# A change to a kernel

A Trainium2 kernel in raw Bass. Each change is traced through the code before it is run; then its result is given, and at the end why.

## The inputs

From the reference program:

~~~python
D_MODEL = 1024
BATCH = 1
SEQ = 256
DEPTH = 1
N_MIXERS = 2
MLSTM_HEADS = 4
MLSTM_DK = 128
MLSTM_DV = D_MODEL // MLSTM_HEADS
MLSTM_CHUNK = 128
QK_WIDTH = MLSTM_HEADS * MLSTM_DK
V_WIDTH = MLSTM_HEADS * MLSTM_DV
N_GATE_COLS = 4 * MLSTM_HEADS
MLSTM_IN_WIDTH = 2 * QK_WIDTH + 2 * V_WIDTH + N_GATE_COLS
FORGET_BIAS = 3.0
POOL_WINDOWS = (2, 4, 8, 16)
POOL_GROUPS = len(POOL_WINDOWS)
POOL_GROUP_WIDTH = D_MODEL // POOL_GROUPS
D_FF = 4 * D_MODEL
PLE_DIM = 256
N_MLSTM_LAYERS = (DEPTH + N_MIXERS - 1) // N_MIXERS
N_POOL_LAYERS = DEPTH // N_MIXERS
EPS = 1e-6
CHUNK = 64
Q_BLOCK = 128
FOX_HEADS = 8
FOX_HEAD_DIM = 64
FOX_WIDTH = FOX_HEADS * FOX_HEAD_DIM
RWKV_HEADS = 8
RWKV_HEAD_DIM = 64
RWKV_WIDTH = RWKV_HEADS * RWKV_HEAD_DIM
W_LORA = 64
A_LORA = 64
G_LORA = 128
GN_EPS = 64e-5
PEER_HEADS = 8
PEER_N_KEYS = 128
PEER_N_EXPERTS = PEER_N_KEYS * PEER_N_KEYS
PEER_HALF = 128
PEER_TOPK = 16
PEER_TOKEN_BLOCK = 128
DN_ALPHA = (2 * DEPTH) ** 0.25
LN_EPS = 1e-5
def setup_inputs(seed=0):
    out = dict(first_inputs(seed))
    for name, value in second_inputs(seed + 1).items():
        if name != "x":
            out[name + "_2"] = value
    return out
def setup_inputs(seed=0):
    import zlib
    import numpy as np
    out = dict(_drawn_inputs(seed))
    spreads = {}
    factors = {'norm_ple': 5.877,
     'ple_gate_b': 26.945,
     'fox_f_bias_2': 38.144,
     'rwkv_w2_2': 8.0,
     'rwkv_k_k_2': 37.732,
     'rwkv_k_a_2': 3.901,
     'rwkv_ln_g_2': 4.872,
     'rwkv_ln_b_2': 33.527,
     'ln1_b_2': 3.963,
     'ln2_b_2': 5.682}
    for name, (base, spread) in spreads.items():
        noise = np.random.default_rng([zlib.crc32(name.encode()), seed]).standard_normal(out[name].shape)
        drawn = base * np.exp(spread * noise) if base else spread * noise
        out[name] = __import__('jax').numpy.asarray(drawn.astype(out[name].dtype))
    for name, factor in factors.items():
        out[name] = (out[name] * factor).astype(out[name].dtype)
    return out
~~~

## The kernel

This version passes the check below. Parts that the changes do not touch are left out, as marked.

~~~python
from contextlib import ExitStack
import concourse.bass as bass
from concourse import mybir
ALU = mybir.AluOpType
ACT = mybir.ActivationFunctionType
F32 = mybir.dt.float32
F32R = mybir.dt.float32r
BF16 = mybir.dt.bfloat16
U32 = mybir.dt.uint32
AX_X = mybir.AxisListType.X
P = 128
S = 256
NT = S // P
D = 1024
KC = D // P
# ... lines 16 to 37 left out
FIRST = {}
_at = 0
for _name, _n in COUNTS:
    FIRST[_name] = _at
    _at += _n
N_ITEMS = _at
RING = 4
# ... lines 45 to 51 left out
T_MIX, T_HEADS, T_MLP, T_PLE, T_X1, T_MERGED, T_X2 = range(7)
GATE_BANK = [6, 4, 6, 6]
# ... lines 54 to 72 left out
def bass_blocks(nc, weights, x_in, p_in, vec_in, rows_in, gate_w_in, lora_in, mb_in, fb_in, out, rest_dram, x2_dram):
    with ExitStack() as ctx:
        base = 16512
        slab = ctx.enter_context(nc.sbuf_tensor("slab", [P, 53208], F32))
# ... lines 77 to 84 stand in the diff
        C0 = 73728
        iota_f = at("iota_f", [P, P], F32, C0)
        ST = at("ST", [P, P], F32, C0 + 512)
        ident = at("ident", [P, P], F32, C0 + 1024)
# ... lines 89 to 97 left out
        A0 = 81664
# ... lines 99 to 137 left out
        YH = at("YH", [P, KC, S], F32R, A0 + 104448)
        YL = at("YL", [P, KC, S], F32R, A0 + 73728)
        nfin = at("nfin", [P, D], F32, A0 + 100352)
        FWH = at("FWH", [P, KC, 8], F32R, M0 + 15488)
        FWL = at("FWL", [P, KC, 8], F32R, M0 + 15744)
# ... lines 143 to 166 left out
        BP = at("BP", [P, 4, S], F32, A0 + 69632)
        rn8 = at("rn8", [RH, S], F32, A0 + 69632)
        T = [at(f"T{k}", [P, 4, S], F32, A0 + 57344 + 4096 * k) for k in range(8)]
        GG = at("GG", [P, 4, S], F32, A0 + 104448)
# ... lines 171 to 176 stand in the diff
        inv["X"] = MINV
        UNITS = NCH * NPAIR // 2
        HU = UNITS // 2
        def product_of(half, h2, crossed):
# ... lines 181 to 192 left out
        R0 = A0 + 65536
        QH = at("QH", [P, 4, S], F32R, R0)
        QL = at("QL", [P, 4, S], F32R, R0 + 4096)
        KK = at("KK", [P, 2, 2, D], F32R, R0 + 16384)
# ... lines 197 to 202 stand in the diff
        bv = at("bv", [P, NT, PH, TOPK], F32, R0 + 9216)
        be = at("be", [P, NT, PH, TOPK], F32, R0 + 10240)
        bp = at("bp", [P, PH, TOPK], U32, R0 + 3584)
        bai = at("bai", [P, PH, TOPK], U32, R0 + 4096)
        bbi = at("bbi", [P, PH, TOPK], U32, R0 + 4608)
        baf = at("baf", [P, PH, TOPK], F32, R0 + 5120)
        bbf = at("bbf", [P, PH, TOPK], F32, R0 + 5632)
        ijg = at("ijg", [P, NT, 3, P], F32, R0 + 6144)
# ... lines 211 to 217 left out
        PS = ctx.enter_context(nc.psum_tensor("PS", [P, 8, 512], F32))
        iota_ps = PS[:, 3, S:S + P]
        sems = {}
        def sem(name):
            if name not in sems:
                sems[name] = ctx.enter_context(nc.semaphore(name))
            return sems[name]
        w_landed = [sem(f"w_landed{i}") for i in range(RING)]
        w_hi, w_lo, w_used = sem("w_hi"), sem("w_lo"), sem("w_used")
# ... lines 227 to 229 left out
        def four(bank):
            return PS[:, bank:bank + 2, :].rearrange("p b (a s) -> p (b a) s", a=2)
# ... lines 232 to 237 left out
        def w1_bank(m):
            return (4, 5, 2, 3)[m % 4]
# ... lines 240 to 258 left out
        def _(sp):
# ... lines 260 to 266 left out
            with sp.Fori(1, N_ITEMS // RING) as i:
                for slot in range(RING):
                    n = i * RING
                    sp.wait_ge(w_lo, n + (slot + 1 - RING))
                    sp.dma_start(RAW[:, slot, :], weights[bass.ds(n + slot, 1)].rearrange("a p d -> p (a d)")).then_inc(w_landed[slot], 16)
            for n in range(full, N_ITEMS):
                sp.wait_ge(w_lo, n + 1 - RING)
# ... lines 274 to 281 left out
        def _(pool):
            made = sem("pool_made")
            count = [0]
            def link(ins):
                count[0] += 1
                ins.then_inc(made, 1)
                pool.wait_ge(made, count[0])
# ... lines 289 to 301 left out
            def split_low(n, slot):
                pool.wait_ge(w_hi, n + 1)
                nc.gpsimd.tensor_tensor(WL[:, slot, :], RAW[:, slot, :], plain(WH[:, slot, :]),
                                        ALU.subtract).then_inc(w_lo, 1)
# ... lines 306 to 336 left out
            for n in range(keys * RING, (keys + 1) * RING):
                pool.wait_ge(w_hi, n + 1)
                nc.gpsimd.tensor_tensor(low_of(n), RAW[:, n % RING, :], plain(high_of(n)), ALU.subtract).then_inc(w_lo, 1)
# ... lines 340 to 346 left out
        def _(act):
            A = nc.scalar.activation
            feed_at = [0]
            def split_high(n, slot, used=None):
                act.wait_ge(w_landed[slot], landed_value(n))
                if used is not None:
                    act.wait_ge(w_used, used)
                nc.scalar.copy(high_of(n), RAW[:, slot, :]).then_inc(w_hi, 1)
            def landed_value(n):
                return 16 * (n // RING + 1)
            def feed(last):
                while feed_at[0] <= min(last + RING - 1, N_ITEMS - 1):
                    n = feed_at[0]
                    keys = FIRST["keys"] <= n < FIRST["keys"] + 2
                    split_high(n, n % RING, n + 1 - RING if n >= RING and not keys else None)
                    feed_at[0] += 1
            def used(n):
                feed(n)
                act.wait_ge(w_used, n + 1)
# ... lines 366 to 386 left out
            first, second = range(4), range(4, KC)
# ... lines 388 to 391 left out
            nc.scalar.copy(FWH[:, :, :], gw[:, :, 16:24]).then_inc(sem("gwh_ready"), 1)
# ... lines 393 to 426 left out
            for e in range(2 * MH):
# ... lines 428 to 437 left out
                feed(FIRST["o"] + e)
                if e == 3:
                    used(FIRST["o"] + 3)
                    for t in range(NT):
                        last = nc.scalar.copy(og[:, t, 0:512], PS[:, 2 + t, :])
# ... lines 443 to 451 left out
            used(FIRST["o"] + 7)
# ... lines 453 to 457 left out
            feed(FIRST["mix_out"])
            head_squares(3)
            head_root(slice(3, 4), 4)
            evac_high(T_HEADS, "head_norm", second, YH)
            feed(FIRST["mix_out"] + 5)
            sumsq(1, 0, lambda t: act.wait_ge(sem("h_half"), 1))
            evac_high(T_MLP, "norm_mlp", first)
            feed(FIRST["mix_out"] + 7)
            sumsq(1, 1, lambda t: act.wait_ge(sem("h_half"), 2))
            evac_high(T_MLP, "norm_mlp", second)
            root(ST[:, 18:20], ST[:, 18:20], 5)
            def z_high(m):
# ... lines 470 to 482 stand in the diff
                        sem("pth_ready"), 1)
            z_high(31)
            feed(FIRST["w2"] + 18)
            sumsq(2, 0, lambda t: act.wait_ge(sem("h_half"), 3))
            evac_high(T_PLE, "norm_ple", first, YH)
            feed(FIRST["w2"] + 31)
            sumsq(2, 1, lambda t: act.wait_ge(sem("h_half"), 4))
            evac_high(T_PLE, "norm_ple", second, YH)
            root(ST[:, 20:22], ST[:, 20:22], 6)
            def embedding_gate(g):
                feed(FIRST["ple_gate"] + 4 * g + 3)
# ... lines 494 to 499 left out
            feed(FIRST["ple_gate"] + 6)
# ... lines 501 to 506 left out
            evac_high(T_X1, "norm_final", second)
            def times_mu(m):
                feed(FIRST["rwkv"] + m)
# ... lines 510 to 518 left out
            for m in range(RW_CHUNKS):
# ... lines 520 to 538 left out
                if m == 7:
# ... lines 540 to 543 left out
                    last.then_inc(sem("scaled_ready"), 1)
# ... lines 545 to 553 left out
            for h2 in range(2):
                rows = slice(64 * h2, 64 * h2 + 64)
                last = nc.scalar.copy(part(VZ[rows], 1 - h2), chunked(SH[rows, V_AT:V_AT + 4, :]))
            last.then_inc(sem("vz_ready"), 1)
            def by_token(n):
                act.wait_ge(sem("tok_mm"), n + 1)
                dst = UV[:, n] if n < NCH else BKT[:, n - NCH]
                nc.scalar.copy(dst.rearrange("p q n -> p (q n)"), PS[:, 7, :]).then_inc(sem("tok_ready"), 1)
            for m in range(8):
                feed(FIRST["fox_qk"] + m)
                if m:
                    by_token(m - 1)
                if m == 2:
                    act.wait_ge(sem("bk_ready"), 1)
                    for c in range(4):
                        last = A(four(0)[:, c, :], SH[:, R_AT + c, :], ACT.Copy, scale=col("r_k", c))
                    last.then_inc(sem("scaled_ready"), 1)
                if m == 7:
# ... lines 572 to 578 stand in the diff
            by_token(7)
            feed(FIRST["fox_v"])
            act.wait_ge(sem("fr_ready"), 1)
            A(fr[:, 1, :], fr[:, 0, :], ACT.Abs).then_inc(sem("log_act"), 1)
            act.wait_ge(sem("log_act"), 4)
# ... lines 584 to 586 left out
            feed(FIRST["fox_v"] + 3)
            def gate_out(g):
                used(FIRST["gates"] + 4 * g + 3)
# ... lines 590 to 601 left out
            def f_pt(h):
# ... lines 603 to 605 left out
                nc.scalar.copy(fpt[:, h % 2, :], PS[:, 4, 0:384]).then_inc(sem("fpt_ready"), 1)
            for k, (_, _, dst, adds, _) in enumerate(INVERSE):
                feed(FIRST["gates"] + (2 + sum(GATE_PARTS[:k])) // 2)
# ... lines 609 to 620 left out
            def yf_high(half):
                act.wait_ge(sem("fo_mm"), 4 * half + 4)
                nc.scalar.copy(YFH[:, 2 * half:2 * half + 2, :].rearrange("p c s -> p (c s)"), PS[:, 5, :]).then_inc(
# ... lines 624 to 658 left out
            for b in range(2):
                act.wait_ge(sem("yr_ready"), b + 1)
                nc.scalar.copy(YRH[:, 2 * b:2 * b + 2, :].rearrange("p c s -> p (c s)"), PS[:, 2 + b, :]).then_inc(
                    sem("yrh_ready"), 1)
            feed(FIRST["p_rwkv"] + 3)
            act.wait_ge(w_used, FIRST["p_rwkv"])
# ... lines 665 to 667 left out
            feed(FIRST["w_o"] + 1)
            evac_high(T_MERGED, None, range(4, KC))
            feed(FIRST["w_o"] + 4)
            def layer_norm(k, ms_val):
                root_table()
                for t in range(NT):
                    if k == 0 and t:
                        feed(FIRST["w_o"] + 6)
                        tile_high(0)
                        feed(FIRST["w_o"] + 7)
# ... lines 678 to 682 left out
                if k == 0:
                    feed(FIRST["keys"] + 1)
                    tile_high(1)
            def tile_high(t):
                tokens = slice(t * P, (t + 1) * P)
                for b in range(4):
                    act.wait_ge(sem("tr_ready"), 4 * (T_X2 + t) + b + 1)
                    nc.scalar.copy(XH[:, 2 * b:2 * b + 2, tokens], tile_pair(t, b)).then_inc(
# ... lines 691 to 694 left out
            def list_parts(l):
                return PS[:, l % 4, :].rearrange("p (t a k) -> p t a k", t=NT, a=2)
            def list_rest(l):
                act.wait_ge(sem("sc_mm"), 2 * NCH + l + 1)
# ... lines 699 to 707 stand in the diff
            act.wait_ge(sem("list_out"), LISTS)
            act.wait_ge(sem("consts_ready"), 3)
            nc.scalar.copy(iota_ps, iota_f[:, :])
            U0 = FIRST["u"]
            feed(U0)
            assert feed_at[0] == U0 + RING
            def u_evac(i, half):
                act.wait_ge(w_used, U0 + 4 * i + 2 * half + 2)
# ... lines 716 to 722 left out
            def rest_high(i, c, first=False):
# ... lines 724 to 726 left out
                nc.scalar.copy(stage[:, c // 2, :, 4 * (c % 2):4 * (c % 2) + 4],
# ... lines 728 to 749 left out
            def split_high_dyn(first, rel, c):
                slot = (first + c) % RING
                act.wait_ge(w_landed[slot], 16 * ((first + c) // RING + 1) + 4 * (rel - c))
                act.wait_ge(w_used, rel + (first + 1 - RING))
                nc.scalar.copy(WH[:, slot, :], RAW[:, slot, :]).then_inc(w_hi, 1)
# ... lines 755 to 764 left out
            nc.scalar.copy(GH[:, :], PS[:, 3, 0:S]).then_inc(sem("ijgT_ready"), 1)
# ... lines 766 to 774 left out
            act.wait_ge(w_used, FIRST["v_table"])
# ... lines 776 to 778 left out
            def c_high(j, slot, first=False):
                if not first:
                    act.wait_ge(w_used, j + (V0 + 1 - RING))
# ... lines 782 to 813 left out
        def _(pe):
            mm = nc.tensor.matmul
# ... lines 816 to 824 left out
            first, second = range(4), range(4, KC)
# ... lines 826 to 832 left out
            def activations(r):
                return lambda k: wait("xl_ready", KC * r + k + 1)
            def split(pairs, dst, start, stop):
                for k, (a, b) in enumerate(pairs):
                    last = mm(dst, a, b, start=start and k == 0, stop=stop and k == len(pairs) - 1)
                return last
            def form_a(first, groups, per_group, xh, xl, bank=lambda g: 2 * (g % 2), free=None, ready=None, behind=None):
                n = first
                for g in range(groups):
                    if free:
                        free(g)
                    for i in range(per_group):
                        if ready and g == 0:
                            ready(i)
                        pe.wait_ge(w_lo, n + 1)
                        for kk in range(2):
                            k = 2 * i + kk
                            wh = WH[:, n % RING, kk * 512:(kk + 1) * 512]
                            wl = WL[:, n % RING, kk * 512:(kk + 1) * 512]
                            for t in range(NT):
                                h, l = xh[:, k, t * P:(t + 1) * P], xl[:, k, t * P:(t + 1) * P]
                                last = split([(h, wh), (h, wl), (l, wh)], PS[:, bank(g) + t, :],
                                             k == 0, k == 2 * per_group - 1)
                        last.then_inc(w_used, 1)
# ... lines 857 to 859 left out
            def item_b(n, dst, chunks=range(KC), ready=None):
                pe.wait_ge(w_lo, n + 1)
                for k in chunks:
                    if ready:
                        ready(k // 2 * 2 + 1)
                    wh, wl = WH[:, n % RING, k * P:(k + 1) * P], WL[:, n % RING, k * P:(k + 1) * P]
# ... lines 866 to 875 stand in the diff
            def small_gates(dst, wh, wl, ready=None):
                for k in range(KC):
                    if ready:
                        ready(k)
                    last = split([(wh[:, k], XH[:, k, :]), (wh[:, k], XL[:, k, :]), (wl[:, k], XH[:, k, :])], dst,
                                 k == 0, k == KC - 1)
                return last
            wait("consts_ready", 1)
            transposes(T_MIX, H, "x_landed0", 16, chunks=first)
            transposes(T_MIX, H, "x_landed1", 16, chunks=second)
            small_gates(PS[0:16, 3, 0:S], GWH[:, :, 0:16], GWL[:, :, 0:16], ready=activations(T_MIX)).then_inc(
                sem("gates_mm"), 1)
            def gate_rows(m):
                wait("qk_out", m - 3)
                if m == 1:
                    roots_as_row(0, 0)
                if m == 3:
                    wait("grow_ready", 1)
                    for c in range(4):
                        last = mm(PS[0:MH, 1 + c // 2, (c % 2) * S:(c % 2 + 1) * S], ident[0:16, 4 * c:4 * c + 4],
                                  grow[:, :], start=True, stop=True)
                    last.then_inc(sem("grow_mm"), 1)
            form_b(FIRST["qk"], 8, lambda m: PS[:, 4 + m % 4, 0:S], gate_rows)
            form_a(FIRST["v"], 2, 4, XH, XL, bank=lambda g: 2 * g, free=lambda g: wait("gr_ready", 1) if g == 0 else None)
            def output_gate(e):
# ... lines 901 to 905 left out
                pe.wait_ge(w_lo, n + 1)
                for kk in range(2):
                    k = 2 * (e % 4) + kk
                    wh, wl = WH[:, n % RING, kk * 512:(kk + 1) * 512], WL[:, n % RING, kk * 512:(kk + 1) * 512]
# ... lines 910 to 912 left out
                last.then_inc(w_used, 1)
            wait("m_ready", 1)
            wait("emt_ready", 1)
            wait("qk_out", 8)
# ... lines 917 to 924 left out
            def scores(h):
# ... lines 926 to 933 left out
                for part_ in range(2):
                    last = mm(PS[:, 6 + h % 2, :], sel4[:, h, :], GRS[:, 2 * part_:2 * part_ + 2, :], start=part_ == 0,
                              stop=part_ == 1)
                last.then_inc(sem("mb_mm"), 1)
            def numerators(e):
# ... lines 939 to 942 left out
                for t in range(NT):
                    sources = range(0, t + 1) if d == 0 else range(t, NT)
                    for sb in sources:
                        last = mm(PS[:, t, 0:MDV + 1], SM[:, e % 2, sb, t * P:(t + 1) * P],
                                  v1[:, sb, h, :], start=(sb == sources[0]), stop=(sb == sources[-1]))
                last.then_inc(sem("num_mm"), 1)
            def head_transposes(heads, value):
                transposes(T_HEADS, XS, "xs_ready", value, chunks=range(2 * heads[0], 2 * heads[-1] + 2))
# ... lines 951 to 962 left out
                else:
                    head_transposes([0, 1], 1)
                numerators(e)
            head_transposes([2], 2)
# ... lines 967 to 983 stand in the diff
                    wait("params_landed", 48)
                    for c in range(2):
                        for t in range(NT):
# ... lines 987 to 993 stand in the diff
            form_a(FIRST["ple"], 1, 1, PTH, PTL)
            transposes(T_PLE, H, "h_half", 4, second)
            form_a(FIRST["ple"] + 1, 1, 1, PTH, PTL, bank=lambda g: 2)
            form_a(FIRST["ple_gate"], 2, 4, YH, YL, bank=lambda g: 4 + 2 * g,
                   ready=lambda i: activations(T_PLE)(2 * i + 1),
# ... lines 999 to 1001 left out
            parts(x1_items, x1_place, first, T_X1)
            transposes(T_X1, H, "h_half", 8, second)
            parts(x1_items[:1], x1_place, second, T_X1)
            roots_as_row(3, 1)
            parts(x1_items[1:], x1_place, second, T_X1)
# ... lines 1007 to 1011 left out
            def second_item(i):
                evacuated_item(2 if i == 3 else i - 3)
                item_b(FIRST["rwkv"] + i, PS[:, second_bank(i), 0:S])
            def decay_and_rate():
# ... lines 1016 to 1018 left out
                for c in range(4):
                    mm(four(0)[:, c, :], lora[0:64, 0, c * P:(c + 1) * P], LT[0:64, 0, :], start=True, stop=True)
                    last = mm(four(2)[:, c, :], lora[64:128, 0, c * P:(c + 1) * P], LT[64:128, 0, :], start=True,
                              stop=True)
                last.then_inc(sem("lora_mm"), 1)
            def key_sums():
                wait("kksq_ready", 4)
                wait("consts_ready", 3)
                for c in range(NPAIR):
                    last = mm(PS[0:RH, 7, 0:S], head_of[:, c, :], kk2[:, c, :], start=(c == 0), stop=(c == NPAIR - 1))
# ... lines 1029 to 1087 left out
            def gate_part(j):
                g, n, k = j // 8, FIRST["gates"] + j // 2, j % 8
                bank = GATE_BANK[g]
                if k == 0:
                    wait(*[("fr_ready", 1), ("fv_ready", 1), ("gate_out", 1), ("gate_out", 3)][g])
                if k % 2 == 0:
                    pe.wait_ge(w_lo, n + 1)
                at_ = (k % 2) * 512
                wh, wl = WH[:, n % RING, at_:at_ + 512], WL[:, n % RING, at_:at_ + 512]
# ... lines 1097 to 1099 left out
                if k % 2:
                    last.then_inc(w_used, 1)
# ... lines 1102 to 1211 left out
            def fox_item(c):
                n = FIRST["p_fox"] + c
                pe.wait_ge(w_lo, n + 1)
                for kk in range(2):
                    k = 2 * (c % 2) + kk
                    wh = WH[:, n % RING, kk * 512:(kk + 1) * 512]
                    wl = WL[:, n % RING, kk * 512:(kk + 1) * 512]
# ... lines 1219 to 1221 left out
                last.then_inc(w_used, 1)
            wait("yt_ready", NCH)
            for b in range(2):
                mm(PS[:, b, :], blk_ones[:, :], YT[:, 2 * b:2 * b + 2, :], start=True, stop=True).then_inc(
# ... lines 1226 to 1228 left out
            for b in range(2):
                wait("ysq_ready", b + 1)
                mm(PS[:, 2 + b, :], blk_ones[:, :], T[0][:, 2 * b:2 * b + 2, :], start=True, stop=True).then_inc(
# ... lines 1232 to 1236 left out
            def item_a(n, i, xh, xl, bank, start, stop, tiles=range(NT)):
                pe.wait_ge(w_lo, n + 1)
                for kk in range(2):
                    k = 2 * i + kk
                    wh = WH[:, n % RING, kk * 512:(kk + 1) * 512]
                    wl = WL[:, n % RING, kk * 512:(kk + 1) * 512]
# ... lines 1243 to 1247 left out
            for g in range(2):
                for i in range(2):
                    wait("yrl_ready", i + 1)
                    item_a(FIRST["p_rwkv"] + 2 * g + i, i, YRH, YRL, 2 * g, i == 0, i == 1).then_inc(w_used, 1)
                    if (g, i) == (1, 0):
                        transposes(T_MERGED, XS, "xs_ready", 4, chunks=range(4))
            for j in range(4):
                g, i = W_O_ORDER[j] // 4, W_O_ORDER[j] % 4
                activations(T_MERGED)(2 * i + 1)
                item_a(FIRST["w_o"] + j, i, XH, XL, 2 * g, i == 0, False).then_inc(w_used, 1)
                if j == 1:
                    transposes(T_MERGED, XS, "xs_ready", 5, chunks=range(4, KC))
            for t in range(NT):
                for j in range(4, 8):
                    g, i = W_O_ORDER[j] // 4, W_O_ORDER[j] % 4
                    activations(T_MERGED)(2 * i + 1)
                    last = item_a(FIRST["w_o"] + j, i, XH, XL, 2 * g, False, i == 3, [t])
                    if t == NT - 1:
                        last.then_inc(w_used, 1 if j < 7 else 3)
                if t == 0:
                    last.then_inc(sem("tile_done"), 1)
            for t in range(NT):
                for c in range(KC):
# ... lines 1271 to 1274 left out
            def list_scores(l):
                pe.wait_ge(w_lo, FIRST["keys"] + 2)
# ... lines 1277 to 1279 left out
                for t in range(NT):
                    h, lo = QH[:, l % 4, t * P:(t + 1) * P], QL[:, l % 4, t * P:(t + 1) * P]
                    dst = PS[:, l % 4, t * 2 * NK:(t + 1) * 2 * NK]
                    mm(dst.rearrange("p (a k) -> p a k", a=2), h, keys, start=True, stop=False)
                    last = mm(dst[:, 0:NK], lo, keys[:, 0, :], start=False, stop=True)
# ... lines 1285 to 1291 stand in the diff
            U0 = FIRST["u"]
            def gates_of(i, c, first=False):
                if not first:
                    pe.wait_ge(sem("gated"), 4 * i + (c - 1))
                elif c >= 2:
                    pe.wait_ge(sem("gated"), c - 1)
                for g in range(2):
                    pe.wait_ge(sem("hot_low"), 8 * i + (2 * c + g + 1))
                    for a in range(2):
                        last = mm(PS[:, 4 + 2 * (c % 2) + g, a * 2 * NK:(a + 1) * 2 * NK], hot_i[:, g, a, :],
                                  hot_j[:, g, a, :, :], start=True, stop=True)
                    last.then_inc(sem("hot_used"), 1)
            def u_body(i, gates=False, first=False):
                for c in range(4):
# ... lines 1306 to 1308 left out
                    pe.wait_ge(w_lo, 4 * i + (U0 + c + 1))
                    for k in range(KC):
                        wh, wl = WH[:, slot, k * P:(k + 1) * P], WL[:, slot, k * P:(k + 1) * P]
                        last = split([(wh, XH[:, k, :]), (wh, XL[:, k, :]), (wl, XH[:, k, :])],
                                     PS[:, c // 2, (c % 2) * S:(c % 2 + 1) * S], k == 0, k == KC - 1)
                    last.then_inc(w_used, 1)
# ... lines 1315 to 1334 left out
            def v_item(j, c, start=False, stop=False, tiles=range(NT)):
                slot = (V0 + c) % RING
                pe.wait_ge(w_lo, j + (V0 + 1))
                pe.wait_ge(sem("cl_ready"), j + 1)
                for t in tiles:
                    h, l = CH[:, c, t * P:(t + 1) * P], CL[:, c, t * P:(t + 1) * P]
                    for half in range(2):
                        wh = WH[:, slot, half * 512:(half + 1) * 512]
                        wl = WL[:, slot, half * 512:(half + 1) * 512]
                        last = split([(h, wh), (h, wl), (l, wh)], PS[:, 2 * t + half, :], start, stop)
                return last
            for c in range(4):
                v_item(c, c, start=(c == 0)).then_inc(w_used, 1)
            with pe.Fori(1, NK // 4 - 1) as i:
                for c in range(4):
                    v_item(4 * i + c, c).then_inc(w_used, 1)
# ... lines 1351 to 1355 left out
        def _(dve):
# ... lines 1357 to 1359 left out
            def link(ins):
                steps[0] += 1
                ins.then_inc(step, 1)
                dve.wait_ge(step, steps[0])
            def wait(name, value):
                if value > 0:
                    dve.wait_ge(sem(name), value)
            def used(n):
                dve.wait_ge(w_used, n + 1)
            def mean_eps(dst, src, scale, eps):
                V.tensor_scalar(dst, src, scale, eps, ALU.mult, ALU.add).then_inc(sem("ms_ready"), 1)
            def root_mean(r):
# ... lines 1372 to 1375 left out
                V.scalar_tensor_tensor(rs, ST[:, 8 + 2 * r:10 + 2 * r], 1.0 / D, rs, ALU.mult, ALU.add).then_inc(
# ... lines 1377 to 1382 left out
            first, second = range(4), range(4, KC)
# ... lines 1384 to 1400 left out
            def qk_copy(m):
                used(FIRST["qk"] + m)
                V.tensor_tensor(qkT[:, m, :], PS[:, 4 + m % 4, 0:S], RB[:, :], ALU.mult).then_inc(sem("qk_out"), 1)
# ... lines 1404 to 1456 left out
            def finish(e):
# ... lines 1458 to 1469 left out
                both = ST[:, 44 + 2 * (e % 2):46 + 2 * (e % 2)]
# ... lines 1471 to 1509 left out
            low_half(T_HEADS, "head_norm", second, YH, YL)
            def add_to_h(at_, per_group, alpha=None, half=None, bank=lambda g: 2 * (g % 2), groups=range(2)):
                for g in groups:
                    used(at_ + per_group * (g + 1) - 1)
                    for t in range(NT):
                        k = slice(g * 512, (g + 1) * 512)
                        src = PS[:, bank(g) + t, :]
                        if alpha is None:
                            last = V.tensor_tensor(H[:, t, k], H[:, t, k], src, ALU.add)
                        else:
                            sums = ST[:, 80 + 2 * g + t:81 + 2 * g + t]
                            last = V.scalar_tensor_tensor(H[:, t, k], H[:, t, k], alpha[:, t:t + 1], src, ALU.mult, ALU.add,
                                                          accum_out=sums)
                    last.then_inc(sem("h_sum" if half is None else half), 1)
            add_to_h(FIRST["mix_out"], 4, half="h_half", bank=lambda g: 2 - 2 * g, groups=[0])
            low_half(T_MLP, "norm_mlp", first)
            add_to_h(FIRST["mix_out"], 4, half="h_half", bank=lambda g: 2 - 2 * g, groups=[1])
            low_half(T_MLP, "norm_mlp", second)
            root_mean(1)
            root_row(1, 2, 1)
            def z_low(m):
                wait("zh_ready", m + 1)
                V.tensor_tensor(ZL[:, m, :], ZF[:, m % 4, :], plain(ZH[:, m, :]), ALU.subtract).then_inc(
# ... lines 1533 to 1538 stand in the diff
                if m >= 1:
                    z_low(m - 1)
                if m == 8:
                    wait("pth_ready", 1)
                    V.tensor_tensor(PTL[:, :, :], PS[:, 0, :].rearrange("p (c s) -> p c s", c=2), plain(PTH[:, :, :]),
# ... lines 1544 to 1555 left out
            low_half(T_PLE, "norm_ple", second, YH, YL)
# ... lines 1557 to 1563 left out
            def embedding(g):
                used(FIRST["ple_gate"] + 4 * g + 3)
                k = slice(g * 512, (g + 1) * 512)
                for t in range(NT):
                    z = PS[:, 4 + 2 * g + t, :]
                    V.scalar_tensor_tensor(z, z, ST[:, 20 + t:21 + t], brow[:, k], ALU.mult, ALU.add).then_inc(
                        sem("rescaled"), 1)
                for t in range(NT):
                    wait("sgp_out", 2 * g + t + 1)
                    link(V.tensor_tensor(PS[:, 2 * g + t, :], PS[:, 2 * g + t, :], SGP[:, t, k], ALU.mult))
                    V.tensor_tensor(H[:, t, k], H[:, t, k], PS[:, 2 * g + t, :], ALU.add).then_inc(sem("h_half"), 1)
# ... lines 1575 to 1585 left out
            def shift(m):
                wait("z_ready", m + 1)
                V.scalar_tensor_tensor(SH[:, m, :], PS[:, second_bank(m), 0:S], ST[:, 48 + m:49 + m], Z[:, m % 4, 0:S],
                                       ALU.mult, ALU.add).then_inc(sem("sh_ready"), 1)
# ... lines 1590 to 1614 left out
            V.tensor_tensor_scan(flat(cum[:, :, :]), resets[:, :], PS[:, 0:2, :].rearrange("p b n -> p (b n)"), 0.0,
                                 ALU.mult, ALU.add).then_inc(sem("cum_ready"), 1)
# ... lines 1617 to 1624 left out
            wait("scaled_ready", 1)
# ... lines 1626 to 1668 left out
            def inverse_inputs(half):
                wait("inv_parts", 8 * half + 8)
                units = slice(UNITS * half, UNITS * half + UNITS)
                V.tensor_tensor(MINV[:, units, :], inv["P0"][:, units, :],
                                eye[:, :].unsqueeze(1).broadcast_to([P, UNITS, CH_T]), ALU.add).then_inc(sem("inv_in"), 1)
# ... lines 1674 to 1679 left out
            for n in range(8):
# ... lines 1681 to 1683 left out
                if n == 2:
                    wait("scaled_ready", 2)
# ... lines 1686 to 1695 left out
            V.tensor_scalar(fr[:, 0, :], fr[:, 0, :], fbias[:, 0:1], None, ALU.add).then_inc(sem("fr_ready"), 1)
# ... lines 1697 to 1753 left out
            def next_state(c):
                wait("su_mm", c + 1)
                sums = PS[:, 2, :].rearrange("p (q n) -> p q n", n=P)
                if c:
                    link(V.tensor_tensor(sums, S2[:, :, :], sums, ALU.add))
# ... lines 1759 to 1776 left out
                    f_norm(h + 1)
            two = lambda x, b: flat(x[:, 2 * b:2 * b + 2, :])
            yf_low(1)
            for b in range(2):
# ... lines 1781 to 1787 stand in the diff
                wait("rstd_ready", b + 1)
                rstd = PS[:, 2 + b, :]
                link(V.tensor_tensor(rstd, two(YC, b), rstd, ALU.mult))
                for c in (2 * b, 2 * b + 1):
                    piece = PS[:, 2 + b, (c % 2) * S:(c % 2 + 1) * S]
                    ins = V.scalar_tensor_tensor(piece, piece, col("ln_g", c), BON[:, c, :], ALU.mult, ALU.add)
# ... lines 1794 to 1803 left out
            for g in range(2):
                used(FIRST["p_fox"] + 2 * g + 1)
# ... lines 1806 to 1810 left out
            for g in range(2):
                used(FIRST["p_rwkv"] + 2 * g + 1)
# ... lines 1813 to 1817 left out
                for t in range(NT):
                    last = V.tensor_tensor(XS[:, t, k], XS[:, t, k], PS[:, 2 * g + t, :], ALU.add)
                last.then_inc(sem("xs_ready"), 1)
                low_half(T_MERGED, None, range(4 * g, 4 * g + 4))
            def layer_norm(k, t, banks, alpha, gain, shift, landed, ready):
# ... lines 1823 to 1825 left out
                for g in range(2):
                    last = V.scalar_tensor_tensor(H[:, t, halves[g]], H[:, t, halves[g]], alpha, PS[:, banks[g], :],
                                                  ALU.mult, ALU.add, accum_out=ST[:, 80 + 2 * t + g:81 + 2 * t + g])
                link(last)
                link(V.tensor_tensor(m, ST[:, 80 + 2 * t:81 + 2 * t], ST[:, 81 + 2 * t:82 + 2 * t], ALU.add))
# ... lines 1831 to 1833 left out
                V.scalar_tensor_tensor(XS[:, t, :], H[:, t, :], m, gain[:, :], ALU.add, ALU.mult)
# ... lines 1835 to 1838 left out
                for part_ in halves:
                    V.scalar_tensor_tensor(H[:, t, part_], XS[:, t, part_], r, shift[:, part_], ALU.mult,
                                           ALU.add).then_inc(sem(ready), 1)
            def tile_low(t):
                tokens = slice(t * P, (t + 1) * P)
                for b in range(4):
                    wait("xh_ready", 8 * T_X2 + 4 * t + b + 1)
                    V.scalar_tensor_tensor(XL[:, 2 * b:2 * b + 2, tokens], tile_pair(t, b), 1.0,
                                           plain(XH[:, 2 * b:2 * b + 2, tokens]), ALU.mult,
                                           ALU.subtract).then_inc(sem("xl_ready"), 1)
            for t in range(NT):
                if t == 0:
                    wait("tile_done", 1)
                else:
                    used(FIRST["w_o"] + 7)
                layer_norm(0, t, [t, 2 + t], ST[:, 104 + t:105 + t], LG1, LB1, 32, "x2_ready")
            tile_low(0)
            tile_low(1)
            def list_rows(l):
                wait("list_rest", l + 1)
# ... lines 1859 to 1864 stand in the diff
                if m >= 2:
                    list_rows(m - 2)
            list_rows(LISTS - 2)
            list_rows(LISTS - 1)
            wait("list_out", LISTS)
            for t in range(NT):
# ... lines 1871 to 1886 left out
                link(V.tensor_tensor(cand[:, :, :, :], pair[:, :, 0, :].unsqueeze(3).broadcast_to(shape),
                                     pair[:, :, 1, :].unsqueeze(2).broadcast_to(shape), ALU.add))
# ... lines 1889 to 1895 left out
                for which, place in ((0, baf), (1, bbf)):
                    flat3 = tmp1[:, :, :, :].rearrange("p h k a -> p (h k) a")
                    link(V.tensor_tensor(flat3, iota_f[:, 0:TOPK].unsqueeze(1).broadcast_to([P, P, TOPK]),
                                         place[:, :, :].rearrange("p h k -> p (h k)").unsqueeze(2).broadcast_to(
# ... lines 1900 to 1906 left out
            both = be[:, :, :, :].rearrange("p t h k -> p (t h) k")
# ... lines 1908 to 1933 left out
            def gate(i, c, first=False):
# ... lines 1935 to 1940 left out
                V.tensor_reduce(sums, PS[:, b:b + 2, :].rearrange(
                    "p b (a l j) -> p j (b a) l", a=2, l=2)[:, first_half], AX_X, ALU.add).then_inc(sem("sums_ready"), 1)
# ... lines 1943 to 1945 left out
                V.tensor_tensor(rest, rest, made(c, 1)[:, second_half], ALU.add).then_inc(sem("gated"), 1)
# ... lines 1947 to 1967 left out
            def v_low(j, c):
                slot = (FIRST["v_table"] + c) % RING
                dve.wait_ge(w_hi, j + (FIRST["v_table"] + 1))
                V.tensor_tensor(WL[:, slot, :], RAW[:, slot, :], plain(WH[:, slot, :]), ALU.subtract).then_inc(w_lo, 1)
            wait("u_bank_free", NK // 2)
            dve.wait_ge(w_lo, FIRST["v_table"])
# ... lines 1974 to 1990 left out
def kernel(**inputs):
# ... lines 1992 to 1998 left out
    def form_b(w):
        return w.reshape(KC, P, -1, P).transpose(2, 1, 0, 3).reshape(-1, P, D)
    w1 = a["mlstm_w_in"][0]
# ... lines 2002 to 2004 left out
    parts = {
# ... lines 2006 to 2053 left out
~~~

## The check

Each version is built for the chip and then run in the instruction-level simulator with its race detector on. The run must end, and the outputs must be finite and agree with the reference within bounds. A version can fail by a data race, a semaphore race, a deadlock, NaN or inf, wrong values, a read of memory that it has not written, or a refusal by the build. The simulator fills memory that was never written with NaN and refuses most reads of bytes that still belong to an earlier tile. The race detector takes semaphore waits and drains, with what follows from them, as order. Queue order serves between TensorE's matmuls and transposes, except in the row-tile case below; on another engine it does not order a compute instruction's write after an earlier compute instruction's read, whatever the distance. It also counts as data races, when nothing orders them, two engines on one PSUM bank and 32-partition quadrant, reads included; two matmuls from different row tiles of one tiling mode into one bank and quadrant; and two Pool instructions in which different Q7 cores both read or both write the same 16 partitions, the cores being counted from each operand's start partition. A wait on an engine's compute instruction covers its earlier compute instructions. Most reads of SBUF or PSUM bytes last written under another tensor's name are refused, padding included.

## Change 1, to the kernel above

~~~diff
--- before.py
+++ after.py
@@ -77,8 +77,8 @@
         def at(name, shape, dt, offset):
             return nc.alloc_sbuf_tensor_at(name, shape, dt, offset=base + offset)
         H = at("H", [P, NT, D], F32, 0)
-        XH = at("XH", [P, KC, S], F32R, 8192)
-        XL = at("XL", [P, KC, S], F32R, 16384)
+        XHL = at("XHL", [P, 2, KC, S], F32R, 8192)
+        XH, XL = XHL[:, 0, :, :], XHL[:, 1, :, :]
         RAW = at("RAW", [P, RING, D], F32, 24576)
         WH = at("WH", [P, RING, D], F32R, 40960)
         WL = at("WL", [P, RING, D], F32R, 57344)
@@ -171,6 +171,7 @@
         BON = at("BON", [P, 4, S], F32, A0 + 108544)
         GL = at("GL", [P, NPAIR, NCH], F32, C0 + 7328)
         LT = at("LT", [P, 2, S], F32, A0 + 112640)
+        rest_1 = at("rest_1", [P, 2, S], F32, A0 + 112640)
         MINV = at("MINV", [P, NCH * NPAIR, CH_T], F32, A0 + 94208)
         INV_AT = {"P0": A0 + 28672, "NO": A0 + 90112, "T0": A0 + 40960, "P1": A0 + 98304, "T1": A0 + 45056}
         inv = {k: at(f"inv_{k}", [P, NCH * NPAIR, CH_T], F32, v) for k, v in INV_AT.items()}
@@ -197,6 +198,7 @@
         SC = at("SC", [P, NT, LISTS, NK], F32, R0 + 32768)
         cand = at("cand", [P, PH, TOPK, TOPK], F32, R0 + 49152)
         tmp1 = at("tmp1", [P, PH, TOPK, TOPK], F32, R0 + 57344)
+        rest_q = at("rest_q", [P, 2, S], F32, R0 + 8192)
         tv = at("tv", [P, LISTS, TOPK], F32, R0)
         ti = at("ti", [P, LISTS, TOPK], U32, R0 + 1024)
         tif = at("tif", [P, LISTS, TOPK], F32, R0 + 2048)
@@ -470,13 +472,14 @@
                 act.wait_ge(sem("zf_ready"), m + 1)
                 nc.scalar.copy(ZH[:, m, :], ZF[:, m % 4, :]).then_inc(sem("zh_ready"), 1)
             for m in range(32):
-                feed(FIRST["w1"] + m)
+                used(FIRST["w1"] + m)
+                nc.scalar.copy(rest_1[:, m % 2, :], PS[:, w1_bank(m), S:2 * S]).then_inc(sem("rest_ready"), 1)
+                if m >= 1:
+                    z_high(m - 1)
                 act.wait_ge(sem("relu_ready"), m + 1)
                 if m >= 4:
                     act.wait_ge(sem("zl_ready"), m - 3)
                 A(ZF[:, m % 4, :], RT[:, m % 4, :], ACT.Square).then_inc(sem("zf_ready"), 1)
-                if m >= 1:
-                    z_high(m - 1)
                 if m == 6:
                     act.wait_ge(sem("ptr_ready"), 1)
                     nc.scalar.copy(PTH[:, :, :], PS[:, 0, :].rearrange("p (c s) -> p c s", c=2)).then_inc(
@@ -572,7 +575,7 @@
                     act.wait_ge(sem("bon_ready"), 1)
                     for c in range(4):
                         last = A(BON[:, c, :], BON[:, c, :], ACT.Identity, bias=col("ln_b", c))
-                    last.then_inc(sem("lnb_ready"), 1)
+                    last.then_inc(sem("scaled_ready"), 1)
             act.wait_ge(sem("lora_mm"), 2)
             nc.scalar.copy(GG[:, :, :].rearrange("p c s -> p (c s)"), PS[:, 0:2, :].rearrange("p b n -> p (b n)")).then_inc(
                 sem("gg_ready"), 1)
@@ -699,9 +702,11 @@
                 nc.scalar.copy(SC[:, :, l, :], list_parts(l)[:, :, 1, :]).then_inc(sem("list_rest"), 1)
             for m in range(LISTS):
                 used(FIRST["peer_q"] + m)
-                nc.scalar.copy(QH[:, m % 4, :], PS[:, 4 + m % 4, 0:S]).then_inc(sem("qh_ready"), 1)
+                nc.scalar.copy(rest_q[:, m % 2, :], PS[:, 4 + m % 4, S:2 * S]).then_inc(sem("rest_ready"), 1)
                 if m >= 2:
                     list_rest(m - 2)
+                act.wait_ge(sem("qk_out"), 8 + m + 1)
+                nc.scalar.copy(QH[:, m % 4, :], PS[:, 4 + m % 4, 0:S]).then_inc(sem("qh_ready"), 1)
             list_rest(LISTS - 2)
             feed(FIRST["u"])
             list_rest(LISTS - 1)
@@ -866,10 +871,21 @@
                     last = split([(wh, XH[:, k, :]), (wh, XL[:, k, :]), (wl, XH[:, k, :])], dst, k == 0, k == KC - 1)
                 if k == KC - 1:
                     last.then_inc(w_used, 1)
-            def form_b(first, count, place, free, ready=None, start=0):
+            def item_w(n, bank, chunks=range(KC), ready=None):
+                pe.wait_ge(w_lo, n + 1)
+                both = PS[:, bank, :].rearrange("p (a s) -> p a s", a=2)
+                for k in chunks:
+                    if ready:
+                        ready(k // 2 * 2 + 1)
+                    wh, wl = WH[:, n % RING, k * P:(k + 1) * P], WL[:, n % RING, k * P:(k + 1) * P]
+                    mm(both, wh, XHL[:, :, k, :], start=(k == 0), stop=False)
+                    last = mm(PS[:, bank, 0:S], wl, XH[:, k, :], start=False, stop=(k == KC - 1))
+                if k == KC - 1:
+                    last.then_inc(w_used, 1)
+            def form_b(first, count, place, free, ready=None, start=0, item=item_b):
                 for m in range(start, count):
                     free(m)
-                    item_b(first + m, place(m), ready=ready if m == 0 else None)
+                    item(first + m, place(m), ready=ready if m == 0 else None)
             def wait(name, value):
                 if value > 0:
                     pe.wait_ge(sem(name), value)
@@ -967,17 +983,16 @@
             form_a(FIRST["mix_out"], 2, 4, YH, YL, bank=lambda g: 2 - 2 * g,
                    free=lambda g: wait("fin_done", 8) if g else wait("o_out", 3), ready=mixed_ready,
                    behind=lambda g, i: transposes(T_MLP, H, "h_half", 1, first) if (g, i) == (1, 1) else None)
-            def parts(items, place, chunks, r):
+            def parts(items, place, chunks, r, item=item_b):
                 for m, n in items:
-                    item_b(n, place(m), chunks, activations(r))
+                    item(n, place(m), chunks, activations(r))
             w1_items = [(m, FIRST["w1"] + m) for m in range(3)]
-            w1_place = lambda m: PS[:, w1_bank(m), 0:S]
-            parts(w1_items[:2], w1_place, first, T_MLP)
+            parts(w1_items[:2], w1_bank, first, T_MLP, item_w)
             transposes(T_MLP, H, "h_half", 2, second)
-            parts(w1_items[2:], w1_place, first, T_MLP)
-            parts(w1_items[:1], w1_place, second, T_MLP)
+            parts(w1_items[2:], w1_bank, first, T_MLP, item_w)
+            parts(w1_items[:1], w1_bank, second, T_MLP, item_w)
             roots_as_row(1, 1)
-            parts(w1_items[1:], w1_place, second, T_MLP)
+            parts(w1_items[1:], w1_bank, second, T_MLP, item_w)
             def embedding_rows(m):
                 wait("relu_ready", m - 3)
                 if m == 5:
@@ -987,7 +1002,7 @@
                             last = tp(PS[:, 0, c * S + t * P:c * S + (t + 1) * P], P2[:, t, c * P:(c + 1) * P],
                                       ident[:, :])
                     last.then_inc(sem("ptr_ready"), 1)
-            form_b(FIRST["w1"], 32, w1_place, embedding_rows, start=3)
+            form_b(FIRST["w1"], 32, w1_bank, embedding_rows, start=3, item=item_w)
             wait("ptl_ready", 1)
             form_a(FIRST["w2"], 2, 16, ZH, ZL, ready=lambda i: wait("zl_ready", 2 * i + 2),
                    behind=lambda g, i: transposes(T_PLE, H, "h_half", 3, first) if (g, i) == (1, 2) else None)
@@ -1285,7 +1300,7 @@
                 last.then_inc(sem("sc_mm"), 1)
             for m in range(LISTS):
                 wait("ql_ready", m - 3)
-                item_b(FIRST["peer_q"] + m, PS[:, 4 + m % 4, 0:S],
+                item_w(FIRST["peer_q"] + m, 4 + m % 4,
                        ready=(lambda k: wait("xl_ready", KC * T_X2 + 4 + k // 2 + 1)) if m == 0 else None)
                 if m:
                     list_scores(m - 1)
@@ -1533,6 +1548,8 @@
                     sem("zl_ready"), 1)
             for m in range(32):
                 used(FIRST["w1"] + m)
+                wait("rest_ready", m + 1)
+                link(V.tensor_tensor(PS[:, w1_bank(m), 0:S], PS[:, w1_bank(m), 0:S], rest_1[:, m % 2, :], ALU.add))
                 wait("zf_ready", m - 3)
                 V.scalar_tensor_tensor(RT[:, m % 4, :], PS[:, w1_bank(m), 0:S], 0.0, RB[:, :], ALU.max,
                                        ALU.mult).then_inc(sem("relu_ready"), 1)
@@ -1781,7 +1798,7 @@
                 wait("gn_mm", b + 1)
                 V.scalar_tensor_tensor(two(YC, b), PS[:, b, :], -1.0 / RN, two(YT, b), ALU.mult,
                                        ALU.add).then_inc(sem("yc_ready"), 1)
-            wait("lnb_ready", 1)
+            wait("scaled_ready", 3)
             wait("gg_ready", 1)
             wait("yc_ready", 2)
             def normed_heads(b):
@@ -1859,6 +1876,9 @@
                 high = PS[:, l % 4, :].rearrange("p (t a k) -> p t a k", t=NT, a=2)[:, :, 0, :]
                 V.tensor_tensor(SC[:, :, l, :], SC[:, :, l, :], high, ALU.add).then_inc(sem("list_out"), 1)
             for m in range(LISTS):
+                wait("rest_ready", 32 + m + 1)
+                q = PS[:, 4 + m % 4, 0:S]
+                V.tensor_tensor(q, q, rest_q[:, m % 2, :], ALU.add).then_inc(sem("qk_out"), 1)
                 wait("qh_ready", m + 1)
                 V.tensor_tensor(QL[:, m % 4, :], PS[:, 4 + m % 4, 0:S], plain(QH[:, m % 4, :]), ALU.subtract).then_inc(
                     sem("ql_ready"), 1)
~~~

### Trace

1. Hunks, in order.
 - XH and XL become two halves of one tensor, XHL, at 8192.
 - New rest_1 (2048 B) at A0+112640, LT's address.
 - New rest_q (2048 B) at R0+8192.
 - ACT w1 loop: `used` replaces `feed`, a rest copy is added, and z_high moves before the Square.
 - ACT fox m == 7: lnb_ready becomes scaled_ready.
 - ACT peer_q: a rest copy, then list_rest, then a qk_out wait and the QH copy.
 - PE: item_w is new; form_b and parts take `item`; w1 and peer_q use item_w.
 - DVE: an added sum for w1 (linked) and for peer_q (qk_out); the lnb wait becomes scaled_ready 3.

2. XHL layout. [P, 2, 8, 256] F32R is 16384 bytes per partition, 8192 to 24576. The half at index 0 starts at 8192 and the half at index 1 at 16384, the old addresses, and RAW still starts at 24576. XH and XL are now access patterns; slicing such a view again already occurs in `list_parts(l)[:, :, 1, :]`. Every writer goes through the one name XHL, so the combined read finds its own name.

3. item_w operands. `XHL[:, :, k, :]` is [128, 2, 256] with partitions in dim 0 and one column run per half: 512 moving columns. `both` is the whole bank as [128, 2, 256], 2 KiB. The Trainium skill's PSUM page allows one matmul up to one bank, 512 fp32, so the shape is legal. F32R is on both operands, as in item_b.

4. Does the accumulation hold? At k = 0, `start=True` clears the bank's bits and writes both halves. The next, `wl` times XH, adds into columns 0:256 with start False. For k = 1 to 7 both instructions add. Columns 0:256 end as wh·XH + wl·XH, and columns 256:512 as wh·XL; their sum is item_b's three products. The second half never gets stop=True. The PSUM page says that last_mm has no observable effect, and list_scores likewise puts stop=True only on the matmul of its a = 0 part while the a = 1 part is read. In `parts`, an item's first visit covers k 0..3 and its second 4..7; items 0, 1, 2 hold banks 4, 5, 2, so no other item's start clears an open one. w_used rises only after k = 7.

5. Are XH and XL ready? For k = 0, ready(1) waits the pair's xl_ready; XL is formed by subtracting XH, so both are present. The peer_q lambda is unchanged and waits XL of token tile 1, whose low halves follow tile 0 on DVE.

6. Call sites. parts calls `item(n, place(m), chunks, activations(r))`; with w1_bank, place(0) is the integer 4, which item_w indexes. form_b gives `item(first + m, place(m), ready=...)`, also an integer for w1. x1 and qk keep item_b with PSUM views. The deleted w1_place has no other printed use; lines 999 to 1001 are left out.

7. w1 loop, trip 0. PE finishes item 0's second chunks before roots_as_row(1, 1). ACT used(w1+0) feeds through w1+3, whose WH slot needs w_used w1 (mix_out finished), then waits w_used w1+1. It copies bank 4's columns 256:512 into rest_1[0]; rest_ready = 1. DVE waits used and rest_ready 1, adds in place and links, then forms relu into RT[0]. Bank 4 passes PE, ACT, DVE by waits, so no bank conflict. ACT then waits relu_ready 1 and squares; zf_ready = 1. DVE's root_row before its loop needs PE's root row, whose ACT root precedes this loop in ACT's queue: no cycle.

8. Trip 1: ACT waits w_used for item 1, copies into rest_1[1], z_high(0) waits zf_ready 1, already issued. DVE z_low(0) waits zh_ready 1, after relu 1. ACT's Square waits relu_ready 2 only. Trip 6: PE's bank-0 transposes come before item 5 and need relu_ready 2; ACT's ptr wait at m = 6 is behind used(w1+6), so it is met. Trip 31: PE needs relu_ready 28; DVE supplied it at trip 27. z_high(31) follows the loop. No circular wait appears.

9. Can rest_1 be overwritten early? ACT at m = 2 writes slot 0, last read by DVE's add at m = 0. ACT's own trip 0 waited relu_ready 1, raised after the linked add. The rule repeats for every m. PE reuses bank 4 at m = 4 behind relu_ready 1, which follows ACT's rest read and DVE's add. RT and ZF reuse: DVE waits zf_ready m−3, and ACT waits zl_ready m−3, whose z_low waited zh_ready. Moving z_high keeps those orders.

10. Placement of rest_1: YH ends at A0+104448+8192 = A0+112640, exactly where rest_1 starts, and BON ends there too. Its end, base+81664+114688, is base+196352, below the slab's 212832 bytes. LT uses those bytes in the later RWKV phase under its own name. Other tenants' offsets during w1 are in left-out lines; none printed overlaps.

11. peer_q. tv is 1024 bytes, [LISTS, 16] of 4 bytes, so LISTS = 16. ACT at m waits w_used, copies rest into rest_q[m % 2], with rest_ready = 32+m+1, matching DVE's wait since w1 gave 32. DVE adds into bank 4+m%4, qk_out = 8+m+1: the qk_copy calls give 8 (PE waits `qk_out` 8), so the first sum makes 9, ACT's value at m = 0. ACT copies QH, qh_ready = m+1, and DVE then reads the sum for QL.

12. Is the unlinked add safe for the QL read on DVE? The Vector page says that queue order does not make a read-after-write safe, but the read waits qh_ready m+1, which ACT raises only after qk_out. That also orders ACT's and DVE's reads of the bank. PE reuses the bank at m+4 behind ql_ready m+1. One PSUM input, one SBUF input and an fp32 output are legal on VectorE.

13. Cycle test. At m = 2 ACT does list_rest(0) before QH 2: it needs sc_mm for list 0, which PE issued after item 1 and which needs QH/QL 0. Middle, m = 8: list 6 follows item 7 and needs ql_ready 7; DVE reached it, with list_rows(4) after QL 6 waiting list_rest 5 from ACT trip 6. At m = 15 list 13 follows item 14. The tail list_rest(14), list_rest(15) follow QH 15. QH slot reuse at m = 4 is behind list_rest(2), so list 0 has been read.

14. rest_q bytes: R0+8192 to R0+10240, between QL's end and KK at R0+16384. It overlaps ijg (6144 to 9216) and bv (9216 on), formed after the lists. DVE's last read raises qk_out 24, ACT raises qh_ready 16, DVE waits it: the later overwrite is ordered. Slot reuse by ACT at m is behind qk_out of m−2. Earlier tenants include YL and T[4], from earlier phases. DVE's layer_norm completes before xl_ready, PE's item and w_used let ACT write. Left-out tenants cannot be tested.

15. scaled_ready: ACT raises it at rwkv m = 7, fox m = 2 and fox m = 7. DVE waits 1, 2, then 3. All printed increments are on one in-order engine and the third is the BON update, so value 3 means what lnb_ready meant. One semaphore name leaves and rest_ready enters.

16. Weighing. No printed line gives a cycle, an unordered pair or a wrong sum. The riskiest access is DVE's in-place sum in a bank ACT reads on both sides of it; `wait("rest_ready", 32 + m + 1)` and ACT's wait on qk_out `8 + m + 1` close it. The remaining doubt is unseen tenants of the two new buffers and unseen uses of the reused semaphores. The forecast is a pass.

Verdict before the run: it passes the check (chance of passing: 83 in 100).

### Result

The version passed the check. It also gave the right result on a Trainium2 chip.

## Why change 1 passed

A near version read memory that it had not written, or went out of bounds:

~~~text
RuntimeError: Attempt to read data for sbuf tensor XHL_52 (id: 10) accessed memory that's potentially conflicting with
  - XH_50 (line 78, 
~~~

From that version to this one:

~~~diff
--- before.py
+++ after.py
@@ -78,7 +78,6 @@
             return nc.alloc_sbuf_tensor_at(name, shape, dt, offset=base + offset)
         H = at("H", [P, NT, D], F32, 0)
-        XH = at("XH", [P, KC, S], F32R, 8192)
-        XL = at("XL", [P, KC, S], F32R, 16384)
         XHL = at("XHL", [P, 2, KC, S], F32R, 8192)
+        XH, XL = XHL[:, 0, :, :], XHL[:, 1, :, :]
         RAW = at("RAW", [P, RING, D], F32, 24576)
         WH = at("WH", [P, RING, D], F32R, 40960)
~~~

The easiest place to break was the new read `XHL[:, :, k, :]` in `item_w`, which takes both halves under one name while other code writes `XH` and `XL`. The line `XH, XL = XHL[:, 0, :, :], XHL[:, 1, :, :]` keeps it right: both are views of the one tensor, so their writes count as writes to XHL. The near version instead kept `at("XH", ...)` and `at("XL", ...)` and put `at("XHL", ...)` over the same bytes. The simulator refused a read of "XHL_52" as "potentially conflicting with" "XH_50"; the reader is likely `item_w`. The rule comes from the check, which refuses most reads of bytes last written under another tensor's name, and from the message. The addresses agree (8192 and 16384), so the refusal concerned names; no chip run of the near version is shown.

The sum holds as well. The Trainium skill's PSUM page lets one matmul fill one bank: 2 × 256 fp32 is 512. The first matmul, with `start=(k == 0)`, clears the bank's written-bits and writes both halves; the `wl` matmul adds to columns 0:256. In the w1 loop `rest_ready`, `link` and `relu_ready` order ACT, DVE and PE; in peer_q `rest_ready`, `qk_out`, `qh_ready` and `ql_ready` do. The run passed in the simulator and was right on a chip.

The trace in hindsight. The forecast was right. Step 2 decided it: "Every writer goes through the one name XHL" is what the near version lacked. Steps 7 to 9 and 11 to 14 close the banks, the rest buffers and the waits, and the recounted values agree: `qk_out` starts at 9 and `rest_ready` at 33 in peer_q. Steps 6, 10, 14 and 15 left open code that is left out: other uses of `w1_place`, tenants of `rest_1` and `rest_q`, and other uses of the semaphores. The pass settles these for the check, and the chip result was right too.

To carry over. When a change makes one operand span two buffers that were allocated separately, check that the writers' names are views of the spanning tensor, since most reads under a new name of bytes last written under another name are refused by this checker even when every address agrees.
